# A change to a kernel

A Trainium2 kernel in raw Bass for eight cores. Each change is traced through the code before it is run; then its result is given, and at the end why.

## The inputs

From the reference program:

~~~python
D_MODEL = 4096
BATCH = 4
SEQ = 2048
DEPTH = 1
ATTN_WIDTH = D_MODEL // 2
CONV_WIDTH = D_MODEL - ATTN_WIDTH
MIX_WIDTH = ATTN_WIDTH + CONV_WIDTH
HEAD_DIM = 128
V_HEAD_DIM = 2 * HEAD_DIM
N_DIFF_HEADS = ATTN_WIDTH // V_HEAD_DIM
CONV_GROUP = 128
N_CONV_GROUPS = CONV_WIDTH // CONV_GROUP
CONV_TAPS = 31
ROPE_THETA = 500000.0
ROPE_DIM = HEAD_DIM // 4
D_FF = -(-8 * D_MODEL // (3 * 256)) * 256
Q_BLOCK = 128
Q_COLS = N_DIFF_HEADS * 2 * HEAD_DIM
K_COLS = N_DIFF_HEADS * 2 * HEAD_DIM
V_COLS = N_DIFF_HEADS * V_HEAD_DIM
GLU_COLS = 2 * CONV_WIDTH
N_IN = Q_COLS + K_COLS + V_COLS + GLU_COLS
DEEPNORM_ALPHA = (2 * DEPTH) ** 0.25
DEEPNORM_BETA = (8 * DEPTH) ** -0.25
LN_EPS = 1e-5
MAX_POS_OFFSET = 1024
kernel_name = 'hybrid_diffattn_conformer_deepnorm'
def setup_inputs(seed: int = 0) -> dict:
    key = jax.random.key(seed)
    ks = jax.random.split(key, 24)
    f32 = jnp.float32
    L, D, F = DEPTH, D_MODEL, D_FF
    def nrm(k, shape, scale):
        return jax.random.normal(k, shape, f32) * scale
    x = nrm(ks[0], (BATCH, SEQ, D), 1.0)
    offset = jax.random.randint(ks[1], (BATCH, 1), 0, MAX_POS_OFFSET, dtype=jnp.int32)
    positions = offset + jnp.arange(SEQ, dtype=jnp.int32)[None, :]
    w_in = nrm(ks[2], (L, D, N_IN), D ** -0.5)
    b_glu = nrm(ks[3], (L, GLU_COLS), 0.02)
    conv_w = nrm(ks[4], (L, CONV_TAPS, CONV_WIDTH), CONV_TAPS ** -0.5)
    conv_b = nrm(ks[5], (L, CONV_WIDTH), 0.02)
    conv_ln_g = 1.0 + nrm(ks[6], (L, CONV_WIDTH), 0.02)
    conv_ln_b = nrm(ks[7], (L, CONV_WIDTH), 0.02)
    lam_q1 = nrm(ks[8], (L, HEAD_DIM), 0.1)
    lam_k1 = nrm(ks[9], (L, HEAD_DIM), 0.1)
    lam_q2 = nrm(ks[10], (L, HEAD_DIM), 0.1)
    lam_k2 = nrm(ks[11], (L, HEAD_DIM), 0.1)
    subln_g = 1.0 + nrm(ks[12], (L, V_HEAD_DIM), 0.02)
    w_o = nrm(ks[13], (L, MIX_WIDTH, D), MIX_WIDTH ** -0.5 * DEEPNORM_BETA)
    ln1_g = 1.0 + nrm(ks[14], (L, D), 0.02)
    ln1_b = nrm(ks[15], (L, D), 0.02)
    w_gate = nrm(ks[16], (L, D, F), D ** -0.5)
    w_up = nrm(ks[17], (L, D, F), D ** -0.5)
    w_down = nrm(ks[18], (L, F, D), F ** -0.5 * DEEPNORM_BETA)
    ln2_g = 1.0 + nrm(ks[19], (L, D), 0.02)
    ln2_b = nrm(ks[20], (L, D), 0.02)
    return {'x': x, 'positions': positions, 'w_in': w_in, 'b_glu': b_glu,
            'conv_w': conv_w, 'conv_b': conv_b, 'conv_ln_g': conv_ln_g, 'conv_ln_b': conv_ln_b,
            'lam_q1': lam_q1, 'lam_k1': lam_k1, 'lam_q2': lam_q2, 'lam_k2': lam_k2,
            'subln_g': subln_g, 'w_o': w_o, 'ln1_g': ln1_g, 'ln1_b': ln1_b,
            'w_gate': w_gate, 'w_up': w_up, 'w_down': w_down, 'ln2_g': ln2_g, 'ln2_b': ln2_b}
~~~

## The kernel

This version passes the check below. Parts that the changes do not touch are left out, as marked.

~~~python
import itertools
import math
import numpy as np
import concourse.bass as bass
import concourse.mybir as mybir
from concourse.bass_utils import run_bass_kernel_spmd
F32 = mybir.dt.float32
BF16 = mybir.dt.bfloat16
I32 = mybir.dt.int32
AF = mybir.ActivationFunctionType
ALU = mybir.AluOpType
AX = mybir.AxisListType
D = 4096
S = 2048
B = 4
TA = 1088
TB = S - TA
# ... lines 18 to 20 left out
KS = 4
KL = 14
NS = (NFB - KL) // KS
NP1 = 8
ALPHA = 2.0 ** 0.25
# ... lines 26 to 30 left out
W_K = 16
# ... lines 32 to 56 left out
class Buf:
    __slots__ = ("name", "writer", "readers", "sem", "cnt", "tw", "tr", "we")
    def __init__(self, name):
        self.name = name
        self.writer = None
        self.readers = []
# ... lines 63 to 67 left out
class SemPool:
# ... lines 69 to 74 left out
    def get(self):
        if self.i == len(self.sems):
            self.sems.append(self.nc.alloc_semaphore(name=f"s{self.i}"))
# ... lines 78 to 81 left out
class Prog:
# ... lines 83 to 89 left out
        self.waited = {e: {} for e in self.eng}
# ... lines 91 to 95 left out
    def buf(self, name, dma=False):
        b = Buf(f"{name}#{self.nid}")
        self.nid += 1
        if dma:
            b.sem = self.sempool.get()
            self.dmabufs.append(b)
        return b
    def _waits(self, eng, toks):
# ... lines 104 to 108 left out
        for t in toks:
            if t is None:
                continue
            key, sem, val, src = t
# ... lines 113 to 118 left out
        for key, (sem, val) in best.items():
            w[key] = val
            out.append((sem, val))
# ... lines 122 to 136 left out
    def ready(self, reads, writes, eng="pe"):
# ... lines 138 to 143 left out
    def _time(self, eng, reads, writes, cost):
        t0 = max(self.clock[eng], self.ready(reads, writes, eng))
# ... lines 146 to 153 left out
    def op(self, eng, fn, reads=(), writes=(), cost=0.2):
        toks = self._deps(reads, writes)
        waits = self._waits(eng, toks)
        self.ecnt[eng] += 1
        tok = ("e_" + eng, self.esem[eng], self.ecnt[eng], eng)
        self.q[eng].append((waits, [fn], (self.esem[eng], 1)))
        self._time(eng, reads, writes, cost)
        self._update(tok, reads, writes)
    def snapshot(self):
        toks = []
        for e in COMPUTE:
            if self.ecnt[e]:
                toks.append(("e_" + e, self.esem[e], self.ecnt[e], "bar"))
        for b in self.dmabufs:
            if b.cnt:
                toks.append(("d_" + b.name, b.sem, b.cnt, "bar"))
        return toks
    def dma(self, queue, fns, reads, writes, owner, nbytes=0, extra=()):
        toks = self._deps(reads, writes) + list(extra)
        waits = self._waits(queue, toks)
        owner.cnt += 16 * len(fns)
        tok = ("d_" + owner.name, owner.sem, owner.cnt, "dma")
        self.q[queue].append((waits, list(fns), (owner.sem, 16)))
        t0 = max(self.clock[queue], self.ready(reads, writes, queue))
        self.clock[queue] = t0 + 0.1 * len(fns)
        if queue == "pool":
            d = max(self.dq.get(queue, 0.0), t0) + nbytes / 315e3
            t1 = d + 2.0
        else:
            d = max(self.dq.get(queue, 0.0), t0) + nbytes / 200e3
            t1 = d + 3.0
        self.dq[queue] = d
        for b in reads:
            b.tr = max(b.tr, t1)
        for b in writes:
            b.tw = t1
            b.tr = 0.0
            b.we = "dma"
        self._update(tok, reads, writes)
# ... lines 193 to 196 left out
    def fence(self, targets, toks=None):
        toks = self.snapshot() if toks is None else toks
        for e in targets:
            self.pending[e] = self.pending[e] + list(toks)
# ... lines 201 to 211 left out
def dvc(n):
    return (150.0 + 1.042 * n) * 1e-3
def acc_(n):
    return (190.0 + 0.834 * n) * 1e-3
class Mem:
# ... lines 217 to 219 left out
        self.cur = base
        self.top = top
    def at(self, name, shape, dt, off):
        n = int(np.prod(shape[1:])) * (2 if dt == BF16 else 4)
        assert off + n <= self.top, (self.tag, name, off, n, self.top)
        return self.nc.alloc_sbuf_tensor_at(self.tag + name, list(shape), dt, offset=off), (off + n + 31) // 32 * 32
    def new(self, name, shape, dt):
        t, self.cur = self.at(name, shape, dt, self.cur)
        return t
def build_variant(nc, P, env, kind):
    tag = "ab"[kind]
    T = TB if kind else TA
    XN = XB0 if kind else TA
    XO = TA - XB0 if kind else 0
    Q0 = TA if kind else 0
    KEYS = S if kind else TA
    G = T // 2
    NCH = 1 if G <= 512 else 2
    CW = G // NCH
    wst, xto, xtp, posb, cst, tmp, yt = (env[k] for k in ("wst", "xto", "xtp", "posb", "cst", "tmp", "yt"))
    kts, qts, vsd, cvd, mts, hsd, rsd, PS = (env[k] for k in ("kts", "qts", "vsd", "cvd", "mts", "hsd", "rsd", "PS"))
    M = Mem(nc, tag, (nc.sbuf_base + 63) // 64 * 64, nc.sbuf_top)
# ... lines 242 to 253 left out
    KR = [CSTb, SETb]
    SLOT0 = M.cur
    SL = [M.at(f"sl{i}", [128, 4096], BF16, SLOT0 + 8192 * i)[0] for i in range(8)]
    SLh = [[P.buf(f"sl{i}{h}", dma=True) for h in range(2)] for i in range(8)]
    XOFF = SLOT0 + 8 * 8192
    XSZ = max(32 * XN * 2, 32 * G * 4)
    ROFF = XOFF + XSZ
    assert XOFF + 32 * T * 4 <= nc.sbuf_top and 32 * T * 4 <= XSZ + 64 * G * 2 + 8192
    XT, xe = M.at("xt", [128, 32, XN], BF16, XOFF)
    XTg = [P.buf(f"xt{k}", dma=True) for k in range(8)]
    BK = [PS[:, 512 * i:512 * (i + 1)] for i in range(8)]
    BKb = [P.buf(f"bk{i}") for i in range(8)]
    class Ring:
# ... lines 267 to 271 left out
        def next(self):
            r = self.ids[self.i % len(self.ids)]
            self.i += 1
            return r
    ringsl = Ring(range(4))
    ringgl = Ring(range(4, 8))
    def slot_half(s, half, widx, src_half=None):
# ... lines 279 to 282 left out
    def load_slot(widx, ring=ringsl):
        s = ring.next()
        for half in range(2):
# ... lines 286 to 293 left out
    NVST = 4
    VST = [m1.new(f"vst{i}", [128, 256], BF16) for i in range(NVST)]
    VSTb = [P.buf(f"vst{i}", dma=True) for i in range(NVST)]
    if kind:
        COSP = m1.new("cosp", [128, 1024], F32)
        SINP = m1.new("sinp", [128, 1024], F32)
        COSPb = P.buf("cossinp")
        p2_start = m1.cur
    COS = m1.new("cos", [128, XN], F32)
    SIN = m1.new("sin", [128, XN], F32)
    COSb = P.buf("cossin")
    if not kind:
        p2_start = m1.cur
# ... lines 307 to 329 left out
    up = [SLh[i][h] for i in range(4) for h in range(2)]
    def sop(eng, fn, reads=(), writes=(), cost=1.2):
        P.op(eng, fn, reads=[CSTb, TMPb, SCRb] + list(reads), writes=[SCRb, SETb] + up + list(writes), cost=cost)
# ... lines 333 to 381 left out
    class Job:
# ... lines 383 to 388 left out
        def part(self, k0, k1):
# ... lines 390 to 399 left out
            rd = [XTg[g] for g in range(k0 // 4, (k1 + 3) // 4)]
# ... lines 401 to 440 left out
    def rope(b1, b2, x0, n, CO, SI, cb, dst, dlist, d0, scale):
        y1, y2 = stgi[0] % NSTG, (stgi[0] + 1) % NSTG
        stgi[0] += 2
        p1, p2 = BK[b1][:, 0:n], BK[b2][:, 0:n]
# ... lines 445 to 458 left out
    def qk(wbase, o, dram, dlist, chunks, CO, SI, cb, scale, ring, first=None, part=None):
        dst = dram[o]
# ... lines 461 to 485 left out
    def vpanel(h, tiles, ring, kmaj=False):
# ... lines 487 to 553 left out
    for half in range(2):
# ... lines 555 to 557 left out
        for _ in range(4):
# ... lines 559 to 568 left out
        if sum(2 for _ in js) >= 8:
            break
    for _ in kmajor([j for q in js for j in q[2:]]):
# ... lines 572 to 576 left out
        for _ in glu(g, gs[g], pre_done[g]):
            pump()
    ringp1 = Ring(range(4, 8))
# ... lines 580 to 599 left out
        for _ in ogen:
# ... lines 601 to 607 left out
        for _ in glu(g):
            pump()
    ringp1.ids = [0, 1, 5, 6, 7] if kind else [0, 1]
# ... lines 611 to 636 left out
    gview = lambda ap: ap.rearrange("p (c w) -> p c w", c=NCH)
    glslots = [SLh[i][h] for i in range(4, 8) for h in range(2)]
    def conv_ln():
        SB = [[2, 3], [6, 7]] if NCH == 2 else [[2], [4]]
        QB = [4, 5] if NCH == 2 else [3]
        def load(gi, g):
            P.dma("sp", [lambda e: e.dma_start(out=CV[:, g, :], in_=cvd[g, :, gi * G:(gi + 1) * G])], reads=[CVD[g]],
                  writes=[CVb[g]] + (glslots if gi == 0 else []), owner=CVb[g], nbytes=256 * G)
        def stats(gi, g):
            x = g % 2
            sb = SB[gi]
            yield ("until", P.ready([CVb[g]], [SQb[x]], "act"))
            P.op("act", lambda e: e.activation(out=SQ[x][:, :], in_=CV[:, g, :], func=AF.Square), reads=[CVb[g]], writes=[SQb[x]], cost=acc_(G))
            def fn(e):
                for c in range(NCH):
                    e.matmul(BK[sb[c]][:, 0:CW], lhsT=ONESC[:, :], rhs=CV[:, g, c * CW:(c + 1) * CW], start=(g == 0), stop=(g == 15))
                for c in range(NCH):
                    ins = e.matmul(BK[QB[c]][:, 0:CW], lhsT=ONESC[:, :], rhs=SQ[x][:, c * CW:(c + 1) * CW], start=(g == 0), stop=(g == 15))
                return ins
            rd, wr = [CVb[g], SQb[x]] + KR, [BKb[b] for b in sb + QB]
            yield rd, wr, lambda: P.op("pe", fn, reads=rd, writes=wr, cost=2 * mmc(G))
        def var(gi):
            sb = SB[gi]
            for c in range(NCH):
                cs = slice(c * CW, (c + 1) * CW)
                P.op("act", lambda e, c=c, cs=cs: e.activation(out=VAR[:, cs], in_=BK[sb[c]][:, 0:CW], func=AF.Square), reads=[BKb[sb[c]]], writes=[VARb], cost=acc_(CW))
                P.op("dve", lambda e, c=c, cs=cs: e.tensor_tensor(out=VAR[:, cs], in0=BK[QB[c]][:, 0:CW], in1=VAR[:, cs], op=ALU.subtract),
                     reads=[BKb[QB[c]], VARb], writes=[VARb], cost=dvc(CW))
            P.op("act", lambda e: e.activation(out=VAR[:, :], in_=VAR[:, :], func=AF.Sqrt, bias=EPSC[:, 0:1], scale=1.0), reads=[VARb] + KR, writes=[VARb], cost=acc_(G) + 1.4)
            P.op("dve", lambda e: e.reciprocal(out=VAR[:, :], in_=VAR[:, :]), reads=[VARb], writes=[VARb], cost=6.5e-3 * G)
        def norm(gi, g):
            x = g % 2
            sb = SB[gi]
            mean = PS[:, 512 * sb[0]:512 * (sb[-1] + 1)].rearrange("p (c w) -> p c w", c=NCH)[:, :, 0:CW]
            P.op("dve", lambda e: e.tensor_tensor(out=gview(YT[x][:, :]), in0=gview(CV[:, g, :]), in1=mean, op=ALU.subtract),
                 reads=[CVb[g]] + [BKb[b] for b in sb], writes=[YTb[x]], cost=dvc(G))
            P.op("dve", lambda e: e.tensor_tensor(out=YT[x][:, :], in0=YT[x][:, :], in1=VAR[:, :], op=ALU.mult),
                 reads=[YTb[x], VARb], writes=[YTb[x]], cost=dvc(G))
            P.op("act", lambda e: e.activation(out=MS[x][:, :], in_=YT[x][:, :], func=AF.Silu,
                                               scale=CST[:, C_CLNG + g:C_CLNG + g + 1], bias=CST[:, C_CLNB + g:C_CLNB + g + 1]),
                 reads=[YTb[x]] + KR, writes=[MSb[x]], cost=acc_(G) + 0.2)
            P.dma("sp", [lambda e: e.dma_start(out=mts[16 + g, :, gi * G:(gi + 1) * G], in_=MS[x][:, :])], reads=[MSb[x]], writes=[MTC[gi][g]], owner=MSb[x], nbytes=256 * G)
        ahead = 3
        for g in range(16 + ahead):
            if g < 16:
                while not conv_end[g]:
                    yield ("conv",)
                yield ("until", conv_end[g])
                load(0, g)
            if g >= ahead:
                yield from stats(0, g - ahead)
        yield None
        var(0)
        for g in range(16 + ahead):
            if g < 16:
                yield None
                norm(0, g)
                load(1, g)
            if g >= ahead:
                yield from stats(1, g - ahead)
        yield None
        var(1)
# ... lines 699 to 704 stand in the diff
        qe = min((q // 128 + 1) * 128, Q0 + T)
        qtiles.append((q, qe - q))
# ... lines 707 to 719 stand in the diff
    p3 = Mem(nc, tag + "p3", SLOT0 + 4 * 8192, SLOT0 + 8 * 8192)
    ER = [[p3.new(f"er{i}{m}", [128, 512], F32) for m in range(2)] for i in range(NEP)]
    PR_ = [p3.new(f"pr{i}", [128, 512], BF16) for i in range(NP_)]
# ... lines 723 to 728 stand in the diff
    PTb = [P.buf("pt") for _ in range(2)]
    SMn = ("nmx", "sum", "w", "lam", "f", "ss", "rs", "rr")
    SMb = [{n: P.buf(n) for n in SMn} for _ in range(4)]
    MTA = [P.buf(f"mta{h}") for h in range(8)]
    eri, pri, pti = [0], [0], [0]
    SPAIR = [2, 4]
    BT, BO = 6, 7
    loaded = set()
    held = [None, None]
    att_fence = [None]
    def head_load(h):
        if h in loaded or h > 7:
            return
        loaded.add(h)
# ... lines 743 to 745 left out
        def gather(dst, dram, n):
            fns = []
            for m in range(2):
                c = 2 * h + m
                o, j = c // 8, c % 8
                for r0, r1, s0 in ((0, 16, 16 * j), (16, 32, 128 + 16 * j), (32, 128, 256 + 96 * j)):
                    fns.append(lambda e, m=m, o=o, r0=r0, r1=r1, s0=s0: e.dma_start(out=dst[r0:r1, m, 0:n], in_=dram[o, s0:s0 + r1 - r0, 0:n]))
            return fns
        o = h // 4
        P.dma("sp", gather(QTH[x], qts, T), reads=QD[o], writes=[QTHb[x]], owner=QTHb[x], nbytes=512 * T, extra=ex)
        P.dma("sp", gather(KTH[x], kts, KEYS), reads=KD[o], writes=[KTHb[x]], owner=KTHb[x], nbytes=512 * KEYS, extra=ex)
        nf = KEYS // 128
        fns = [lambda e, i=i: e.dma_start(out=VH[x][:, i:i + 8, :], in_=vsd[h, 128 * i:128 * (i + 8), :].rearrange("(t p) c -> p t c", p=128))
               for i in range(0, nf, 8)]
        if KEYS % 128:
            fns.append(lambda e: e.dma_start(out=VH[x][0:KEYS % 128, nf, :], in_=vsd[h, 128 * nf:KEYS, :]))
        P.dma("sp", fns, reads=VD[h], writes=[VHb[x]], owner=VHb[x], nbytes=512 * KEYS, extra=ex)
    class Step:
        def __init__(self, h, i, idx):
            self.h, self.x = h, h % 2
            self.qs, self.nq = qtiles[i]
            self.q0 = self.qs - Q0
# ... lines 768 to 777 left out
        def qk(self, ci, p):
# ... lines 779 to 781 left out
            rd, wr = [QTHb[x], KTHb[x]] + KR, [BKb[bk], BKb[bk + 1]]
            def emit():
                diag = c0 <= self.dk0 < c0 + w
                for m in range(2):
                    def fn(e, m=m):
                        ins = e.matmul(BK[bk + m][0:nq, 0:w], lhsT=QTH[x][:, m, self.q0:self.q0 + nq], rhs=KTH[x][:, m, c0:c0 + w],
                                       start=True, stop=not diag)
                        if diag:
                            dw = self.kend - self.dk0
                            off = self.qs - self.dk0
                            ins = e.matmul(BK[bk + m][0:nq, self.dk0 - c0:self.kend - c0], lhsT=IDENT[:, off:off + nq], rhs=MASK[:, 0:dw],
                                           start=False, stop=True)
                        return ins
                    P.op("pe", fn, reads=rd, writes=[BKb[bk + m]], cost=mmc(w) + (0.08 if diag else 0))
# ... lines 796 to 814 left out
        def factors(self):
# ... lines 816 to 818 left out
            mm = sm[0:nq, 32:34]
# ... lines 820 to 851 left out
        def tr(self, ci):
# ... lines 853 to 856 left out
            rd, wr = [PRb[pr]] + KR, [BKb[BT]]
            def emit():
                def fn(e):
                    for j in range(nj):
                        kw = min(128, w - 128 * j)
                        ins = e.matmul(BK[BT][0:kw, j * 128:j * 128 + nq], lhsT=PR_[pr][0:nq, j * 128:j * 128 + kw], rhs=IDENT[0:nq, 0:nq],
                                       start=True, stop=True)
                    return ins
                P.op("pe", fn, reads=rd, writes=wr, cost=nj * 0.081)
            return rd, wr, emit
        def trout(self, ci):
# ... lines 868 to 874 left out
            src = BK[BT][0:kw, 0:nj * 128].rearrange("p (j q) -> p j q", j=nj)[:, :, 0:nq]
            P.op("act", lambda e: e.activation(out=PT[pt][0:kw, 0:nj, 0:nq], in_=src, func=AF.Copy),
                 reads=[BKb[BT]], writes=[PTb[pt]], cost=acc_(nj * nq))
        def pv(self, ci):
            x, nq = self.x, self.nq
            c0, w = self.chunks[ci]
            assert held[x] == self.h
# ... lines 882 to 884 left out
            rd, wr = [PTb[pt], VHb[x]], [BKb[BO]]
            def emit():
                def fn(e):
                    for j in range(nj):
                        kw = min(128, w - 128 * j)
                        ins = e.matmul(BK[BO][0:nq, 0:256], lhsT=PT[pt][0:kw, j, 0:nq], rhs=VH[x][0:kw, c0 // 128 + j, :],
                                       start=(ci == 0 and j == 0), stop=(lastc and j == nj - 1))
                    return ins
                P.op("pe", fn, reads=rd, writes=wr, cost=nj * mmc(256))
            return rd, wr, emit
        def post_a(self):
            nq, sm, sb, y = self.nq, self.sm, self.sb, self.y
            P.op("act", lambda e: e.activation(out=OC[y][0:nq, :], in_=BK[BO][0:nq, 0:256], func=AF.Copy),
                 reads=[BKb[BO]], writes=[OCb[y]], cost=acc_(256))
        def post_b(self):
            nq, sm, sb, y = self.nq, self.sm, self.sb, self.y
            P.op("act", lambda e: e.activation(out=ON[y][0:nq, :], in_=OC[y][0:nq, :], func=AF.Square, accum_out=sm[0:nq, 36:37]),
                 reads=[OCb[y]], writes=[ONb[y], sb["ss"]], cost=acc_(256) + 0.2)
# ... lines 903 to 908 left out
        def post_d(self):
            nq, sm, sb, y = self.nq, self.sm, self.sb, self.y
            P.op("dve", lambda e: e.scalar_tensor_tensor(out=ON[y][0:nq, :], in0=OC[y][0:nq, :], scalar=sm[0:nq, 38:39], in1=G8[0:nq, :],
                                                         op0=ALU.mult, op1=ALU.mult),
                 reads=[OCb[y], sb["rr"]] + KR, writes=[ONb[y]], cost=dvc(256) + 0.06)
        def ot(self):
            nq, y = self.nq, self.y
            rd, wr = [ONb[y]] + KR, [BKb[BT]]
            def emit():
                def fn(e):
                    for c in range(2):
                        ins = e.matmul(BK[BT][:, c * 128:c * 128 + nq], lhsT=ON[y][0:nq, c * 128:(c + 1) * 128], rhs=IDENT[0:nq, 0:nq],
                                       start=True, stop=True)
                    return ins
                P.op("pe", fn, reads=rd, writes=wr, cost=0.162)
# ... lines 924 to 936 stand in the diff
        work = []
        idx = 0
        for h in range(8):
            for i in range(len(qtiles)):
                st = Step(h, i, idx)
                idx += 1
                work += [(st, ci) for ci in range(len(st.chunks))]
# ... lines 944 to 949 stand in the diff
            p, er = slot % 2, slot % NEP
            if cur:
                if ci == 0 and st.q0 == 0:
                    if not has(st.h):
                        yield ("need", st.h)
                    head_load(st.h)
# ... lines 956 to 961 stand in the diff
                yield t.ot()
                t.otout()
            fa, facs = facs, None
            if fa:
                for f in fa[1][0]:
                    f()
            if cur:
                st.mx(ci, p)
            tq, trq = trq, []
            for t, c in tq:
                yield t.tr(c)
            if fa:
                for f in fa[1][1]:
                    f()
            nq_, norm = norm, []
            for t, stage in nq_:
                (t.post_a, t.post_b, t.post_c)[stage]()
                if stage < 2:
                    norm.append((t, stage + 1))
                else:
                    t.post_d()
                    otq.append(t)
            for t, c in pvq:
                yield t.pv(c)
                if c == len(t.chunks) - 1:
                    norm.append((t, 0))
            pvq = []
            if cur:
                st.exp(ci, p, er)
            for t, c in tq:
                t.trout(c)
                pvq.append((t, c))
            n = 0
            while comb and (n == 0 or len(comb) > 4):
                t, c = comb.pop(0)
                t.combine(c)
                trq.append((t, c))
                n += 1
                if n == 1 and len(comb) <= 4:
                    break
            if fa:
                for f in fa[1][2]:
                    f()
                comb += [(fa[0], c) for c in range(len(fa[0].chunks))]
# ... lines 1006 to 1060 stand in the diff
            self.bufs = [BKb[b] for b in banks]
            self.ap = PS[:, 512 * banks[0]:512 * (banks[-1] + 1)].rearrange("p (c w) -> p c w", c=NCH)[:, :, 0:CW]
        def mm(self, c):
            return BK[self.banks[c]][:, 0:CW]
    class Units:
        def __init__(self, groups):
            self.u = [Unit(g) for g in groups]
            self.i = 0
            self.pin = set()
        def next(self):
            while True:
                k = self.i % len(self.u)
                self.i += 1
                if k not in self.pin:
# ... lines 1075 to 1081 stand in the diff
        if nxt[0] is None:
            for r in fl[0]:
                nxt[0] = r
                break
            else:
                nxt[0] = False
        return nxt[0]
    def fill_step():
        if not fill_peek():
            return False
        nxt[0] = None
        fill_peek()
        return True
    def weave(gen):
        for ms in gen:
            if ms is None:
# ... lines 1098 to 1107 left out
            if ms[0] == "until":
                while P.clock["pe"] < ms[1] and fill_step():
                    pass
# ... lines 1111 to 1115 left out
            rd, wr, emit = ms
            while True:
                pe = P.clock["pe"]
                ra = P.ready(rd, wr)
# ... lines 1120 to 1127 left out
    if kind:
        while fill_step():
            pass
        ringp1.ids = list(range(8))
        for _ in vpanel(7, own_v, ringp1, kmaj=True):
            pass
        first = [load_slot(W_K + i) for i in range(4)]
        for _ in load_x(xtp, 1024):
            pass
        for _ in qk(W_K, 0, kts, KD[0], prev_k, COSP, SINP, COSPb, 1.0, ringp1, first):
            pass
        done.add(("pk", 0))
        ringp1.ids = [0, 1]
# ... lines 1141 to 1143 left out
    P.fence(("act", "dve"), att_fence[0])
    weave(attention())
    while fill_step():
        pass
    ringsl.ids = list(range(5))
    snap3 = P.snapshot()
    S0 = SLOT0 + 5 * 8192
    GB = (G * 4 + 31) // 32 * 32
    f0 = S0
    XRES, AST, SQC = [None] * 2, [None] * 2, [None] * 2
    for i in range(2):
        XRES[i], f0 = M.at(f"xres{i}", [128, G], F32, f0)
        AST[i], f0 = M.at(f"ast{i}", [128, G], F32, f0)
    SUMV, f0 = M.at("sumv", [128, G], F32, f0)
    SQV, f0 = M.at("sqv", [128, G], F32, f0)
    LTMP, f0 = M.at("ltmp", [128, G], F32, f0)
    HRB = KS * T * 2
    HR0 = SLOT0 + 4 * 8192
    RS0 = HR0 + 2 * HRB
    E0 = RS0 + 2 * T * 4
    assert f0 <= E0
    HID = [None] * 2
    for i in range(2):
        SQC[i], E0 = M.at(f"sqc{i}", [128, G], F32, E0)
        HID[i], E0 = M.at(f"hid{i}", [128, G], BF16, E0)
    assert E0 <= SLOT0 + 8 * 8192
    XRESb = [P.buf("xres", dma=True) for _ in range(2)]
    ASTb = [P.buf("ast", dma=True) for _ in range(2)]
# ... lines 1172 to 1178 stand in the diff
    def ln_accum(dc, A, Ab):
        x = dc % 2
        SU, SV, SC = ln["SUMV"], ln["SQV"], ln["SQC"]
        SUb, SVb, SCb = ln["SUMVb"], ln["SQVb"], ln["SQCb"]
        if dc == 0:
            P.op("dve", lambda e: e.tensor_copy(out=SU[:, :], in_=A), reads=[Ab], writes=[SUb], cost=dvc(G / 2))
            P.op("act", lambda e: e.activation(out=SV[:, :], in_=A, func=AF.Square), reads=[Ab], writes=[SVb], cost=acc_(G))
        else:
            P.op("dve", lambda e: e.tensor_tensor(out=SU[:, :], in0=SU[:, :], in1=A, op=ALU.add), reads=[Ab, SUb], writes=[SUb], cost=dvc(G))
            P.op("act", lambda e: e.activation(out=SC[x][:, :], in_=A, func=AF.Square), reads=[Ab], writes=[SCb[x]], cost=acc_(G))
            P.op("dve", lambda e: e.tensor_tensor(out=SV[:, :], in0=SV[:, :], in1=SC[x][:, :], op=ALU.add), reads=[SCb[x], SVb], writes=[SVb], cost=dvc(G))
    def ln_mm(u, src, rd):
        def fn(e):
            for c in range(NCH):
                ins = e.matmul(u.mm(c), lhsT=ONESF[:, :], rhs=src[:, c * CW:(c + 1) * CW], start=True, stop=True)
            return ins
        P.op("pe", fn, reads=rd + KR, writes=u.bufs, cost=4 * mmc(G))
    def ln_stats():
        us, uq = UN.next(), UN.next()
        LT, LTb = ln["LTMP"], ln["LSTb"]
        ln_mm(us, ln["SUMV"], [ln["SUMVb"]])
        ln_mm(uq, ln["SQV"], [ln["SQVb"]])
        P.op("act", lambda e: e.activation(out=GV(LT), in_=us.ap, func=AF.Square), reads=us.bufs, writes=[LTb], cost=acc_(G))
        P.op("dve", lambda e: e.tensor_tensor(out=GV(LT), in0=uq.ap, in1=GV(LT), op=ALU.subtract), reads=uq.bufs + [LTb], writes=[LTb], cost=dvc(G))
        P.op("act", lambda e: e.activation(out=LT[:, :], in_=LT[:, :], func=AF.Sqrt, bias=EPSC[:, 0:1], scale=1.0), reads=[LTb] + KR, writes=[LTb], cost=acc_(G) + 1.4)
        P.op("dve", lambda e: e.reciprocal(out=uq.ap, in_=GV(LT)), reads=[LTb], writes=uq.bufs, cost=6.5e-3 * G)
        UN.pin = {UN.u.index(us), UN.u.index(uq)}
        return us, uq
    def ln_norm(A, Ab, us, uq):
# ... lines 1208 to 1214 stand in the diff
        ln_norm(A, ACCb[dc], us, uq)
        P.op("act", lambda e: e.activation(out=HB[gi][:, dc, :], in_=A, func=AF.Identity, scale=CST[:, C_LN1G + dc:C_LN1G + dc + 1],
                                           bias=CST[:, C_LN1B + dc:C_LN1B + dc + 1]), reads=[ACCb[dc]] + KR, writes=[HBb[gi][dc]], cost=acc_(G) + 0.2)
        P.op("act", lambda e: e.activation(out=AST[x][:, :], in_=A, func=AF.Identity, scale=AG1[:, dc:dc + 1], bias=AB1[:, dc:dc + 1]),
             reads=[ACCb[dc]] + KR, writes=[ASTb[x]], cost=acc_(G) + 0.2)
        P.dma("act", [lambda e: e.dma_start(out=rsd[dc, :, gi * G:(gi + 1) * G], in_=AST[x][:, :])], reads=[ASTb[x]], writes=[RSD[gi][dc]], owner=ASTb[x], nbytes=512 * G)
    def xres_load(dc, gi):
        x = dc % 2
        t0 = XO + gi * G
        P.dma("sp", [lambda e: e.dma_start(out=XRES[x][:, :], in_=xres_src[:, dc, t0:t0 + G])], reads=[], writes=[XRESb[x]], owner=XRESb[x], nbytes=512 * G)
    def wo_chunk(dc, gi):
        s = load_slot(W_O + dc)
        x = dc % 2
        if dc == 0:
            xres_load(0, gi)
        if dc < 31:
            xres_load(dc + 1, gi)
        u = UN.next()
        def fn(e):
            for kc in range(32):
                for c in range(NCH):
                    ins = e.matmul(u.mm(c), lhsT=SL[s][:, kc * 128:(kc + 1) * 128], rhs=HB[gi][:, mpos(kc), c * CW:(c + 1) * CW], start=(kc == 0), stop=(kc == 31))
            return ins
        P.op("pe", fn, reads=HBb[gi] + SLh[s], writes=u.bufs, cost=32 * NCH * mmc(CW))
        P.op("dve", lambda e: e.scalar_tensor_tensor(out=gview(ACC[:, dc, :]), in0=GV(XRES[x]), scalar=ALPHA, in1=u.ap, op0=ALU.mult, op1=ALU.add),
             reads=[XRESb[x]] + u.bufs, writes=[ACCb[dc]], cost=dvc(G))
        ln_accum(dc, ACC[:, dc, :], ACCb[dc])
    HSD = [[P.buf("hsd") for _ in range(NFB)] for _ in range(2)]
    hidi = [0]
    def GU(fb, groups):
        sg_, su = load_slot(W_GT + fb), load_slot(W_UP + fb)
        for gi in groups:
            ug, uu = UN.next(), UN.next()
            x = hidi[0] % 2
            hidi[0] += 1
            for s, u in ((sg_, ug), (su, uu)):
                for c in range(NCH):
                    def fn(e, s=s, u=u, c=c, gi=gi):
                        for kc in range(32):
                            ins = e.matmul(u.mm(c), lhsT=SL[s][:, kc * 128:(kc + 1) * 128], rhs=HB[gi][:, kc, c * CW:(c + 1) * CW], start=(kc == 0), stop=(kc == 31))
                        return ins
                    P.op("pe", fn, reads=HBb[gi] + SLh[s], writes=u.bufs, cost=32 * mmc(CW))
            P.op("act", lambda e, x=x, ug=ug: e.activation(out=GV(SQC[x]), in_=ug.ap, func=AF.Silu), reads=ug.bufs, writes=[SQCb[x]], cost=acc_(G))
            P.op("dve", lambda e, x=x, uu=uu: e.tensor_tensor(out=GV(HID[x]), in0=GV(SQC[x]), in1=uu.ap, op=ALU.mult),
# ... lines 1259 to 1273 stand in the diff
    us, uq = ln_stats()
    for k in range(NP1 - 1):
        for dc in range(32 * k // (NP1 - 1), 32 * (k + 1) // (NP1 - 1)):
            ln1_chunk(dc, us, uq, 1)
        GU(k + 1, [0])
    UN.pin = set()
    for fb in range(NP1):
        GU(fb, [1])
    NB = 2 * NCH
    YA, _ = M.at("ya", [128, 32, T], F32, XOFF)
    YAb = [P.buf(f"ya{i}") for i in range(32)]
    HR = [M.at(f"hr{i}", [128, KS, T], BF16, HR0 + HRB * i)[0] for i in range(2)]
    HRb = [P.buf(f"hr{i}", dma=True) for i in range(2)]
    YD = [P.buf(f"yd{q}", dma=True) for q in range(4)]
    bview = lambda ap: ap.rearrange("p (c w) -> p c w", c=NB)
    lnold = SLh[4] + XRESb + ASTb + [SUMVb, SQVb, LSTb]
    wide = [list(range(i, i + NB)) for i in range(0, 8, NB)]
    wi = [0]
    def hid_load(sp):
        P.dma("sp", [lambda e, fi=fi: e.dma_start(out=HR[sp % 2][:, fi, :], in_=hsd[KS * sp + fi, :, :][:, 0:T]) for fi in range(KS)],
              reads=[HSD[gi][KS * sp + fi] for gi in range(2) for fi in range(KS)], writes=[HRb[sp % 2]] + (lnold if sp < 2 else []), owner=HRb[sp % 2],
              nbytes=KS * 256 * T)
    def res_load(q):
        d0 = 8 * q
        old = ACCb if q < 2 else HBb[0] + HBb[1]
        P.dma("sp", [lambda e: e.dma_start(out=YA[:, d0:d0 + 8, :], in_=rsd[d0:d0 + 8, :, 0:T].rearrange("c p t -> p c t"))],
              reads=[RSD[gi][dc] for gi in range(2) for dc in range(d0, d0 + 8)], writes=YAb[d0:d0 + 8] + old, owner=YD[q], nbytes=8 * 512 * T)
# ... lines 1301 to 1309 left out
    order = [(sp, q) for h in range(2) for sp in range(2) for q in range(2 * h, 2 * h + 2)] + [(sp, q) for sp in range(2, NS) for q in range(4)]
    for sp, q in order:
        for _ in range(1):
            s = load_slot(W_DW + 4 * sp + q)
            for dcl in range(8):
                dc = 8 * q + dcl
                banks = wide[wi[0] % len(wide)]
                wi[0] += 1
                def fn(e, banks=banks, s=s, dcl=dcl, sp=sp):
                    for c in range(NB):
                        for fi in range(KS):
                            ins = e.matmul(BK[banks[c]][:, 0:CW], lhsT=SL[s][:, (dcl * KS + fi) * 128:(dcl * KS + fi + 1) * 128],
                                           rhs=HR[sp % 2][:, fi, c * CW:(c + 1) * CW], start=(fi == 0), stop=(fi == KS - 1))
                    return ins
                P.op("pe", fn, reads=[HRb[sp % 2], SLh[s][dcl // 4]], writes=[BKb[b] for b in banks], cost=KS * NB * mmc(CW))
                src = PS[:, 512 * banks[0]:512 * (banks[-1] + 1)].rearrange("p (c w) -> p c w", c=NB)[:, :, 0:CW]
                y = bview(YA[:, dc, :])
                P.op("dve", lambda e, src=src, y=y: e.tensor_tensor(out=y, in0=y, in1=src, op=ALU.add),
                     reads=[YAb[dc]] + [BKb[b] for b in banks], writes=[YAb[dc]], cost=dvc(T))
        if q == 3 and sp + 2 < NS:
            hid_load(sp + 2)
    HF0 = [RS0, HR0]
    HF = [M.at(f"hf{i}", [128, KL, G], BF16, HF0[i])[0] for i in range(2)]
    assert HF0[0] + KL * G * 2 <= SLOT0 + 8 * 8192 and KL * G * 2 <= 2 * HRB
    HFb = [P.buf(f"hf{i}", dma=True) for i in range(2)]
    WP = [M.at(f"wp{i}", [128, KL * 128], BF16, SLOT0 + 4096 * i)[0] for i in range(4)]
    WPb = [P.buf(f"wp{i}", dma=True) for i in range(4)]
    e0 = SLOT0 + 2 * 8192
# ... lines 1338 to 1345 left out
    ln.update(SUMV=T2["s"], SQV=T2["v"], LTMP=T2["l"], SQC=[T2["c0"], T2["c1"]], SUMVb=P.buf("s2"), SQVb=P.buf("v2"), LSTb=P.buf("l2"),
              SQCb=[P.buf("c2") for _ in range(2)])
    for gi in range(2):
        k0 = KS * NS
# ... lines 1350 to 1355 left out
        dc, x = n % 32, n % 4
# ... lines 1357 to 1369 left out
        gi, dc, x = n // 32, n % 32, n % 4
# ... lines 1371 to 1388 left out
    for dc in range(32):
        ln2_chunk(dc, us, uq, 1)
    P.barrier()
def build_program():
    nc = bass.Bass("TRN2", target_bir_lowering=False)
    dr = lambda n, s, dt, kind: nc.dram_tensor(n, s, dt, kind=kind).ap()
    env = dict(
        wst=dr("wst", [NSLOT * 128, 4096], F32, "ExternalInput"),
        xto=dr("xto", [D, TA], F32, "ExternalInput"),
# ... lines 1398 to 1401 left out
        kind=dr("kind", [1, 16], I32, "ExternalInput"),
# ... lines 1403 to 1408 left out
        rsd=dr("rsd", [32, 128, TA], F32, "Internal"),
        mts=dr("mts", [32, 128, TA], BF16, "Internal"),
        PS=nc.alloc_psum_tensor("ps", [128, 4096], F32),
# ... lines 1412 to 1414 left out
    for kind in range(2):
        pool.rewind()
        P = Prog(nc, pool)
# ... lines 1418 to 1465 left out
    for dc in range(32):
# ... lines 1467 to 1470 left out
    for sp in range(NS):
# ... lines 1472 to 1479 left out
def prep_inputs(inp):
# ... lines 1481 to 1500 left out
    for b in range(B):
        posb = np.ascontiguousarray(np.broadcast_to(pos[b][None, :], (128, S)))
        for kind in range(2):
            xto = np.zeros((D, TA), dtype=np.float32)
# ... lines 1505 to 1522 left out
~~~

## The check

Each version is built for the chip and then run in the instruction-level simulator with its race detector on. The run must end, and the outputs must be finite and agree with the reference within bounds. A version can fail by a data race, a semaphore race, a deadlock, NaN or inf, wrong values, a read of memory that it has not written, or a refusal by the build. The simulator fills memory that was never written with NaN and refuses most reads of bytes that still belong to an earlier tile. The race detector takes semaphore waits and drains, with what follows from them, as order. Queue order serves between TensorE's matmuls and transposes, except in the row-tile case below; on another engine it does not order a compute instruction's write after an earlier compute instruction's read, whatever the distance. It also counts as data races, when nothing orders them, two engines on one PSUM bank and 32-partition quadrant, reads included; two matmuls from different row tiles of one tiling mode into one bank and quadrant; and two Pool instructions in which different Q7 cores both read or both write the same 16 partitions, the cores being counted from each operand's start partition. A wait on an engine's compute instruction covers its earlier compute instructions. Most reads of SBUF or PSUM bytes last written under another tensor's name are refused, padding included.

## Change 1, to the kernel above

~~~diff
--- before.py
+++ after.py
@@ -699,6 +699,16 @@
         for g in range(16):
             yield None
             norm(1, g)
+    HB = [M.at(f"hb{i}", [128, 32, G], BF16, ROFF + 64 * G * i)[0] for i in range(2)]
+    ACC, _ = M.at("acc", [128, 32, G], F32, XOFF)
+    HBb = [[P.buf(f"hb{i}{k}") for k in range(32)] for i in range(2)]
+    MHd = [P.buf("mhd", dma=True) for _ in range(3)]
+    ACCb = [P.buf(f"acc{i}") for i in range(32)]
+    NXP = 6 if kind else 2
+    XRESPb = [P.buf("xresp", dma=True) for _ in range(NXP)]
+    RSD = [[P.buf("rsd") for _ in range(32)] for _ in range(2)]
+    mpos = lambda kc: (kc - 16) % 32
+    xres_src = xto.rearrange("(c p) t -> p c t", p=128)
     qtiles = []
     q = Q0
     while q < Q0 + T:
@@ -707,13 +717,18 @@
         q = qe
     NKT = -(-KEYS // 128)
     p2 = Mem(nc, tag + "p2", p2_start, nc.sbuf_top)
-    QTH = [p2.new(f"qth{i}", [128, 2, T], BF16) for i in range(2)]
-    KTH = [p2.new(f"kth{i}", [128, 2, KEYS], BF16) for i in range(2)]
-    VH = [p2.new(f"vh{i}", [128, NKT, 256], BF16) for i in range(2)]
-    MST = [p2.new(f"mst{i}", [128, 2, T], BF16) for i in range(2)]
+    QTH, KTH, VH, MST = [], [], [], []
+    for i in range(2):
+        QTH.append(p2.new(f"qth{i}", [128, 2, T], BF16))
+        KTH.append(p2.new(f"kth{i}", [128, 2, KEYS], BF16))
+        VH.append(p2.new(f"vh{i}", [128, NKT, 256], BF16))
+        MST.append(p2.new(f"mst{i}", [128, 2, T], BF16))
+    assert p2.cur - p2_start >= 0 and ROFF + 64 * G <= p2_start + 4 * T + 4 * KEYS + 512 * NKT + 4 * T
     ON = [p2.new(f"on{i}", [128, 256], BF16) for i in range(2)]
     SMALL = [p2.new(f"small{i}", [128, 40], F32) for i in range(4)]
     XRESP = [p2.new(f"xresp{i}", [128, G], F32) for i in range(2)]
+    if kind:
+        XRESP += [M.at(f"xresp{2 + i}", [128, G], F32, o)[0] for i, o in enumerate(SLOT0 + 3 * 8192 + 4 * G * k for k in range(4))]
     NEP, NP_ = 7, 3
     PT = [p2.new(f"pt{i}", [128, 4, 128], BF16) for i in range(2)]
     OC = [None, p2.new("oc1", [128, 256], F32)]
@@ -723,6 +738,7 @@
     OC[0] = p3.new("oc0", [128, 256], F32)
     OCb = [P.buf(f"oc{i}") for i in range(2)]
     QTHb, KTHb, VHb, MSTb = ([P.buf(n, dma=True) for _ in range(2)] for n in ("qth", "kth", "vh", "mst"))
+    set0 = [QTHb[0], KTHb[0], VHb[0], MSTb[0]]
     ONb = [P.buf("on") for _ in range(2)]
     ERb = [[P.buf("er") for _ in range(2)] for _ in range(NEP)]
     PRb = [P.buf("pr") for _ in range(NP_)]
@@ -924,13 +940,23 @@
             return rd, wr, emit
         def otout(self):
             nq, y, z = self.nq, self.y, self.h % 2
-            src = BK[BT][:, 0:256].rearrange("p (c q) -> p c q", c=2)[:, :, 0:nq]
-            P.op("act", lambda e: e.activation(out=MST[z][:, :, self.q0:self.q0 + nq], in_=src, func=AF.Copy),
-                 reads=[BKb[BT]], writes=[MSTb[z]], cost=acc_(256))
+            view = BK[BT][:, 0:256].rearrange("p (c q) -> p c q", c=2)
+            n0 = min(max(G - self.q0, 0), nq) if self.h == 7 else 0
+            if n0:
+                k0 = mpos(14)
+                P.op("act", lambda e: e.activation(out=HB[0][:, k0:k0 + 2, self.q0:self.q0 + n0], in_=view[:, :, 0:n0], func=AF.Copy),
+                     reads=[BKb[BT]], writes=HBb[0][k0:k0 + 2] + set0, cost=acc_(2 * n0))
+            if n0 < nq:
+                P.op("act", lambda e: e.activation(out=MST[z][:, :, self.q0 + n0:self.q0 + nq], in_=view[:, :, n0:nq], func=AF.Copy),
+                     reads=[BKb[BT]], writes=[MSTb[z]], cost=acc_(2 * (nq - n0)))
             if self.last:
                 h = self.h
-                P.dma("sp", [lambda e: e.dma_start(out=mts[2 * h:2 * h + 2, :, 0:T].rearrange("c d t -> d c t"), in_=MST[z][:, :, :])],
+                t0 = G if h == 7 else 0
+                P.dma("sp", [lambda e: e.dma_start(out=mts[2 * h:2 * h + 2, :, t0:T].rearrange("c d t -> d c t"), in_=MST[z][:, :, t0:T])],
                       reads=[MSTb[z]], writes=[MTA[h]], owner=MSTb[z], nbytes=512 * T)
+    def mix_early():
+        P.dma("sp", [lambda e, q=q: e.dma_start(out=HB[0][:, mpos(q):mpos(q) + 7, :], in_=mts[q:q + 7, :, 0:G].rearrange("c p t -> p c t")) for q in (0, 7)],
+              reads=MTA[0:7], writes=[HBb[0][mpos(k)] for k in range(14)] + set0 + VSTb + [COSPb if kind else COSb], owner=MHd[0], nbytes=14 * 256 * G)
     need = {h: [("pk", h // 4), ("pv", h)] if kind else [("k", h // 4), ("v", h), ("q", h // 4)] for h in range(8)}
     has = lambda h: all(n in done for n in need.get(h, []))
     def attention():
@@ -944,6 +970,7 @@
         comb, trq, pvq, norm, otq = [], [], [], [], []
         facs = None
         slot = since = 0
+        early = [False]
         while slot < len(work) or comb or trq or pvq or norm or otq or facs:
             cur = work[slot] if slot < len(work) else None
             st, ci = cur if cur else (None, None)
@@ -956,6 +983,9 @@
                 since = since + 1 if st.q0 or ci else 0
                 if since >= 8 and st.h < 7 and has(st.h + 1):
                     head_load(st.h + 1)
+                if st.h == 7 and since >= 8 and MTA[6].writer is not None and not early[0]:
+                    early[0] = True
+                    mix_early()
                 yield st.qk(ci, p)
             oq, otq = otq, []
             for t in oq:
@@ -1006,55 +1036,63 @@
             if cur and ci == len(st.chunks) - 1:
                 facs = (st, st.factors())
             slot += 1
-    HB = [M.at(f"hb{i}", [128, 32, G], BF16, ROFF + 64 * G * i)[0] for i in range(2)]
-    ACC, _ = M.at("acc", [128, 32, G], F32, XOFF)
-    HBb = [[P.buf(f"hb{i}{k}") for k in range(32)] for i in range(2)]
-    MHd = [P.buf("mhd", dma=True) for _ in range(2)]
-    ACCb = [P.buf(f"acc{i}") for i in range(32)]
-    XRESPb = [P.buf("xresp", dma=True) for _ in range(2)]
-    mpos = lambda kc: (kc - 16) % 32
-    xres_src = xto.rearrange("(c p) t -> p c t", p=128)
-    def mix_load(half, gi, over=()):
+    def mix_load(half, gi, over=(), place=None):
         tsl = slice(gi * G, (gi + 1) * G)
         k0 = 16 * half
+        hb = gi if place is None else place
         rd = MTC[gi] if half else MTA
-        P.dma("sp", [lambda e, q=q: e.dma_start(out=HB[gi][:, mpos(k0 + 4 * q):mpos(k0 + 4 * q) + 4, :], in_=mts[k0 + 4 * q:k0 + 4 * q + 4, :, tsl].rearrange("c p t -> p c t"))
-                     for q in range(4)], reads=rd, writes=[HBb[gi][mpos(k)] for k in range(k0, k0 + 16)] + list(over), owner=MHd[gi], nbytes=16 * 256 * G)
-    def wo_half(gi, half, units, XR, XRb, first):
-        tsl = slice(gi * G, (gi + 1) * G)
+        P.dma("sp", [lambda e, q=q: e.dma_start(out=HB[hb][:, mpos(k0 + 4 * q):mpos(k0 + 4 * q) + 4, :], in_=mts[k0 + 4 * q:k0 + 4 * q + 4, :, tsl].rearrange("c p t -> p c t"))
+                     for q in range(4)], reads=rd, writes=[HBb[hb][mpos(k)] for k in range(k0, k0 + 16)] + list(over), owner=MHd[1 + hb], nbytes=16 * 256 * G)
+    def wo_half(gi, half, units, XR, XRb, mode):
         k0 = 16 * half
+        hb = gi if mode == "second" else 0
         s = None
         for dc in range(32):
             if dc % 2 == 0:
                 s = ringsl.next()
             hh = dc % 2
+            x = dc % len(XR)
             slot_half(s, hh, W_O + dc, half)
-            if first:
-                x = dc % 2
-                P.dma("sp", [lambda e, x=x, dc=dc: e.dma_start(out=XR[x][:, :], in_=xres_src[:, dc, XO + tsl.start:XO + tsl.stop])], reads=[], writes=[XRb[x]], owner=XRb[x],
-                      nbytes=512 * G)
-            banks = [units.next() for _ in range(NCH)] if first else None
-            u = None if first else units.next()
+            if mode != "second":
+                ah = 4 if len(XR) > 2 else 1
+                for d in (range(ah + 1) if dc == 0 else (dc + ah,) if dc + ah < 32 else ()):
+                    y, t0 = d % len(XR), XO + gi * G
+                    P.dma("sp", [lambda e, y=y, d=d, t0=t0: e.dma_start(out=XR[y][:, :], in_=xres_src[:, d, t0:t0 + G])], reads=[], writes=[XRb[y]] + (SLh[3] if kind and 2 <= d < 6 and mode == "first" else []), owner=XRb[y], nbytes=512 * G)
+            elif gi:
+                if dc == 0:
+                    part_load(0)
+                if dc < 31:
+                    part_load(dc + 1)
+            woven = mode != "second"
+            banks = [units.next() for _ in range(NCH)] if woven else None
+            u = None if woven else units.next()
             for c in range(NCH):
-                out, ob = (BK[banks[c]][:, 0:CW], [BKb[banks[c]]]) if first else (u.mm(c), u.bufs)
+                out, ob = (BK[banks[c]][:, 0:CW], [BKb[banks[c]]]) if woven else (u.mm(c), u.bufs)
                 for k1 in range(0, 16, 4):
-                    rd = [SLh[s][hh]] + [HBb[gi][mpos(k0 + k)] for k in range(k1, k1 + 4)]
+                    rd = [SLh[s][hh]] + [HBb[hb][mpos(k0 + k)] for k in range(k1, k1 + 4)]
                     yield rd, ob
                     def fn(e, out=out, s=s, hh=hh, k1=k1, c=c):
                         for k in range(k1, k1 + 4):
                             ins = e.matmul(out, lhsT=SL[s][:, hh * 2048 + k * 128:hh * 2048 + (k + 1) * 128],
-                                           rhs=HB[gi][:, mpos(k0 + k), c * CW:(c + 1) * CW], start=(k == 0), stop=(k == 15))
+                                           rhs=HB[hb][:, mpos(k0 + k), c * CW:(c + 1) * CW], start=(k == 0), stop=(k == 15))
                         return ins
                     P.op("pe", fn, reads=rd, writes=ob, cost=4 * mmc(CW))
-                if first:
+                if woven:
                     cs = slice(c * CW, (c + 1) * CW)
-                    P.op("dve", lambda e, x=x, cs=cs, out=out, dc=dc: e.scalar_tensor_tensor(out=ACC[:, dc, cs], in0=XR[x][:, cs], scalar=ALPHA, in1=out,
-                                                                                      op0=ALU.mult, op1=ALU.add),
-                         reads=[XRb[x]] + ob, writes=[ACCb[dc]], cost=dvc(CW))
-            if not first:
+                    dst, db = (ACC[:, dc, cs], ACCb[dc]) if mode == "first" else (XR[x][:, cs], XRb[x])
+                    P.op("dve", lambda e, x=x, cs=cs, out=out, dst=dst: e.scalar_tensor_tensor(out=dst, in0=XR[x][:, cs], scalar=ALPHA, in1=out,
+                                                                                              op0=ALU.mult, op1=ALU.add),
+                         reads=[XRb[x]] + ob, writes=[db], cost=dvc(CW))
+            if mode == "memory":
+                P.dma("sp", [lambda e, x=x, dc=dc: e.dma_start(out=rsd[dc, :, G:2 * G], in_=XR[x][:, :])], reads=[XRb[x]], writes=[RSD[1][dc]], owner=XRb[x], nbytes=512 * G)
+            if mode == "second":
                 a = gview(ACC[:, dc, :])
-                P.op("dve", lambda e, a=a, u=u: e.tensor_tensor(out=a, in0=a, in1=u.ap, op=ALU.add), reads=[ACCb[dc]] + u.bufs, writes=[ACCb[dc]], cost=dvc(G))
+                i0, ib = (gview(XR[x][:, :]), [XRb[x]]) if gi else (a, [ACCb[dc]])
+                P.op("dve", lambda e, a=a, u=u, i0=i0: e.tensor_tensor(out=a, in0=i0, in1=u.ap, op=ALU.add), reads=ib + u.bufs, writes=[ACCb[dc]], cost=dvc(G))
                 ln_accum(dc, ACC[:, dc, :], ACCb[dc])
+    def part_load(dc):
+        x = dc % 2
+        P.dma("sp", [lambda e: e.dma_start(out=XRES[x][:, :], in_=rsd[dc, :, G:2 * G])], reads=[RSD[1][dc]], writes=[XRESb[x]], owner=XRESb[x], nbytes=512 * G)
     class Unit:
         def __init__(self, banks):
             self.banks = banks
@@ -1075,7 +1113,12 @@
                     return self.u[k]
     def wo_pre():
         mix_load(1, 0, RTb + STGb + VSTb + [COSPb if kind else COSb])
-        yield from wo_half(0, 1, ringp1, XRESP, XRESPb, True)
+        if kind:
+            ringsl.ids = [0, 1, 2]
+        yield from wo_half(0, 1, ringp1, XRESP, XRESPb, "first")
+        if kind:
+            mix_load(1, 1, place=0)
+            yield from wo_half(1, 1, ringp1, XRESP, XRESPb, "memory")
     fl = [itertools.chain(ogen, () if kind else wo_pre())]
     nxt = [None]
     def fill_peek():
@@ -1172,7 +1215,10 @@
     SQCb = [P.buf("sqc") for _ in range(2)]
     HIDb = [P.buf("hid", dma=True) for _ in range(2)]
     SUMVb, SQVb, LSTb = P.buf("sumv"), P.buf("sqv"), P.buf("lst")
-    P.fence(("act", "dve", "sp", "pool"), snap3)
+    P.fence(("act", "dve", "sp"), snap3)
+    for h in range(2):
+        SLh[4][h].readers += snap3
+        SLh[3][h].readers += [t for b in XRESPb for t in [b.writer] + b.readers]
     UN = Units([[i] for i in range(8)] if NCH == 1 else [[2 * i, 2 * i + 1] for i in range(4)])
     GV = lambda t: gview(t[:, :])
     ln = dict(SUMV=SUMV, SQV=SQV, LTMP=LTMP, SQC=SQC, SUMVb=SUMVb, SQVb=SQVb, LSTb=LSTb, SQCb=SQCb)
@@ -1208,7 +1254,6 @@
         a = gview(A)
         P.op("dve", lambda e: e.tensor_tensor(out=a, in0=a, in1=us.ap, op=ALU.subtract), reads=[Ab] + us.bufs, writes=[Ab], cost=dvc(G))
         P.op("dve", lambda e: e.tensor_tensor(out=a, in0=a, in1=uq.ap, op=ALU.mult), reads=[Ab] + uq.bufs, writes=[Ab], cost=dvc(G))
-    RSD = [[P.buf("rsd") for _ in range(32)] for _ in range(2)]
     def ln1_chunk(dc, us, uq, gi):
         x = dc % 2
         A = ACC[:, dc, :]
@@ -1259,15 +1304,23 @@
                  reads=[SQCb[x]] + uu.bufs, writes=[HIDb[x]], cost=dvc(G))
             P.dma("sp", [lambda e, x=x, gi=gi: e.dma_start(out=hsd[fb, :, gi * G:(gi + 1) * G], in_=HID[x][:, :])], reads=[HIDb[x]], writes=[HSD[gi][fb]], owner=HIDb[x],
                   nbytes=256 * G)
-    mix_load(0, 0)
-    mix_load(1, 1)
+    if not kind:
+        mix_load(1, 1)
     mix_load(0, 1)
-    for _ in wo_half(0, 0, UN, XRES, XRESb, False):
+    for _ in wo_half(0, 0, UN, XRES, XRESb, "second"):
         pass
     us, uq = ln_stats()
+    second = wo_half(1, 0, UN, XRES, XRESb, "second") if kind else None
     for dc in range(32):
         ln1_chunk(dc, us, uq, 0)
-        wo_chunk(dc, 1)
+        if kind:
+            for _ in range(4 * NCH):
+                next(second)
+        else:
+            wo_chunk(dc, 1)
+    if kind:
+        for _ in second:
+            pass
     UN.pin = set()
     ringsl.ids = list(range(4))
     GU(0, [0])
~~~

### Trace

1. Hunks in order.
 - HB, ACC, HBb, MHd (now 3), XRESPb (6 for kind 1), RSD and mpos move up.
 - p2 interleaves QTH, KTH, VH and MST per set. Kind 1 gains four XRESP tiles in slot 3's bytes.
 - `set0` names the buffers of set 0.
 - `otout` splits head 7 between HB[0] and MST. `mix_early` loads HB[0] chunks 16..29 during head 7.
 - `mix_load` gains `place`. `wo_half` gains the modes first, memory and second; `part_load` is new.
 - `wo_pre` for kind 1 sets ring ids [0,1,2] and adds a "memory" pass.
 - The snap3 fence drops pool, and SLh[3] and SLh[4] get extra readers.
 - The tail interleaves the second group's "second" generator with ln1_chunk.

2. Does HB[0] stay inside set 0? Kind 0: G=544, so HB[0] is 34816 bytes with its upper half starting at ROFF+17408. Set 0 is 4352+4352+4608+4352=17664 bytes. Kind 1: HB[0] is 30720 bytes and set 0 is 3840+8192+8192+3840=24064. The first m1 line is not printed, so p2_start cannot be formed exactly, but the new assert states exactly `ROFF + 64 * G <= p2_start + ...`. Under that bound no byte of set 1, ON, SMALL or XRESP is touched. Total p2 size is only reordered.

3. Is set 0 dead when `mix_early` is emitted? Head 7 uses x=1 and head 6 uses x=0. The call requires `MTA[6].writer is not None`, set in head 6's last otout, after its last qk, pv and ot. The DMA lists `set0` as writes, so it waits on PE's readers of QTH/KTH/VH and on the MST[0] store. `head_load(8)` returns. VSTb and COSb/COSPb are also listed. RT and STG are not: in the old kernel mix_load(1,0) took the lower half over RT/STG/VST/COS; whether either reaches the upper half is not printed. Head 7 needs its K panel first, and head_load on the same sp queue waits on KD's writers, which are the panel's stores. No unordered access is shown.

4. Is `mix_early` certain to be issued? Kind 0: nine query tiles with 1,1,1,1,2,2,2,2,3 chunks make 15 slots per head. Number head 7's slots from 0. Head 6's last tile gets its factors in slot 0, combines in 1, 2, 3, last tr in 4, last pv in 5, post_a/b/c in 6, 7, 8, and ot in 9. MTA[6] gets its writer in slot 9, and the test in slot 10 sees since=10≥8. Slots 10..14 remain. Kind 1: tiles of 64 and seven of 128 rows, four with 3 chunks and four with 4, make 28 slots; the last tile has one chunk more and still ends near slot 10. The load is issued.

5. Are HB[0] chunks complete? mix_early covers mpos(0..6)=16..22 and mpos(7..13)=23..29. Head 7 gives mpos(14)=30 and 31. Kind 0 tile q0=512: n0=min(32,128)=32, MST gets 544..640; later tiles have n0=0. Kind 1 tile q0=448: n0=32. Columns 0..G-1 all land in HB[0], and the store takes `MST[z][:, :, t0:T]` with t0=G, every column written. mix_load(0,1) reads mts from G on, matching. ACT reading PSUM and writing bf16 SBUF is legal. Both copies list BKb[BT]; the HB copies list set0, so they follow the early DMA or the set's readers.

6. Extra XRESP tiles: 4·1920=7680 bytes, below 8192, so inside slot 3. Could a weight load meet them? `ringsl.ids = [0, 1, 2]` is set before wo_half. The first loads d=2..5 list `SLh[3]`, waiting on any matmul still reading it. d=8 reuses tile 2 under XRESPb[2]. After attention, SLh[3].readers gets each tile's writer and readers; in "memory" mode the last reader is the rsd store. A slot 3 load therefore waits for it. The generator order in lines 1141-1143 is not printed, so a later ringsl user cannot be excluded by reading alone.

7. Prefetch with six tiles, ah=4: dc=0 loads 0..4; dc=10 loads 14 into tile 2, last used by dc=8, whose DVE op and store were already emitted; dc=27 loads 31; later none. With two tiles, ah=1: dc=0 loads 0 and 1, dc=1 loads 2 into tile 0 after dc=0's DVE. Load and store of one tile share a semaphore, but each waits for the other through DVE or WAR, so only one is in flight.

8. Does dropping pool from the fence expose bytes? Slots 0..2 are guarded by SLh. Slot 4 held p3 tiles: `SLh[4][h].readers += snap3` closes it. Slots 5..7 are not in `range(5)`, and XRES, AST and the LN tiles there are written by sp, act and dve, which stay fenced.

9. HB[0] lower half, kind 1: mix_load(1,1,place=0) rewrites chunks 0..15 and waits for the "first" matmuls through HBb[0]. "memory" reads hb=0; "second" with gi=0 reads mpos(0..15)=16..31 of HB[0]; gi=1 reads HB[1] 16..31 from mix_load(0,1). All four half-sums are counted: conv group 1 plus ALPHA·x goes through rsd and returns by part_load as in0. Kind 0 still loads both halves of HB[1] for wo_chunk.

10. Semaphores: could a wait be met by other increments? MHd[2] in kind 0 has two loads in flight, values 64 and 128. wo_chunk reads all of HBb[1], and `best` keeps one value per key, so it needs the final one. MHd[1]'s second load waits on matmuls that waited for the first. MHd[0] has one user, total 32. A DMA count is trusted only at its full value, as the Trainium skill's DMA page demands.

11. The interleave, kind 1, NCH=1: four `next` per dc. In dc=0 they stop at k1=12, before the last matmul. In dc=1, ln1_chunk(1) is emitted first, then the next call emits the matmul and the DVE write of ACC[0], after ln1_chunk(0). A middle trip is alike; the trailing loop finishes dc=31. The pinned units keep us and uq; six remain. SUMV's overwrite waits for the ln_mm read. part_load(dc+1) is emitted after dc-1's DVE read of the same tile. ln1's later rsd store for gi=1 writes RSD[1][dc], so it waits for part_load.

12. Deadlock: each dependency, including the snap3 tokens, names an earlier emission, so in-order queues cannot form a cycle. Added semaphores: one MHd and four XRESPb in kind 1; the total is not printed.

13. No fault was found. The riskiest access is mix_early's DMA over live attention memory, closed by `+ set0 + VSTb` and the MTA[6] test; next is slot 3, closed by the SLh[3] entries. Unprinted ring use in kind 1 leaves some doubt. The forecast is a pass.

Verdict before the run: it passes the check (chance of passing: 80 in 100).

### Result

The version passed the check. It also gave the right result on a Trainium2 chip.

## Why change 1 passed

A near version failed with a data race:

~~~text
RaceCondition: Single-core race (core 0)
WRITE(bxresp2_247) without proper synchronization with prior op WRITE(bhb0_228) that updates s59 to 16, but this WRITE only waited on s59 >= 0. Both are SDMA packets (numbered per (queue, engine) ring, over the whole run, in the order their producers registered them): prior is packets on HWDGE queue of SP (qSPDynamicHW) engines 0,1,2,3,4,5,6,7,8,9,10,11,12,13,14,15 (#307 on engine 0); current is packets on HWDGE queue of SP (qSPDynamicHW) engines 0,1,2,3,4,5,6,7,8,9,10,11,12,13,14,15 (#310 on engine 0): same ring (engine 0), but no packet from #307 up to (not including) #310 carries DMB or WB, [cut]
[cut]
~~~

From that version to this one (the hunks that bear on the fault; one other is left out):

~~~diff
--- before.py
+++ after.py
@@ -729,7 +729,5 @@
     XRESP = [p2.new(f"xresp{i}", [128, G], F32) for i in range(2)]
     if kind:
-        assert p2_start - ROFF >= 36 * G
-        XRESP += [M.at(f"xresp{2 + i}", [128, G], F32, o)[0] for i, o in enumerate((ROFF + 32 * G, XOFF + 128 * G, XOFF + 132 * G))]
-        assert 136 * G <= 64 * XN
+        XRESP += [M.at(f"xresp{2 + i}", [128, G], F32, o)[0] for i, o in enumerate(SLOT0 + 3 * 8192 + 4 * G * k for k in range(4))]
     NEP, NP_ = 7, 3
     PT = [p2.new(f"pt{i}", [128, 4, 128], BF16) for i in range(2)]
@@ -1057,8 +1055,8 @@
             slot_half(s, hh, W_O + dc, half)
             if mode != "second":
-                ah = 3 if len(XR) > 2 else 1
+                ah = 4 if len(XR) > 2 else 1
                 for d in (range(ah + 1) if dc == 0 else (dc + ah,) if dc + ah < 32 else ()):
                     y, t0 = d % len(XR), XO + gi * G
-                    P.dma("sp", [lambda e, y=y, d=d, t0=t0: e.dma_start(out=XR[y][:, :], in_=xres_src[:, d, t0:t0 + G])], reads=[], writes=[XRb[y]] + (XTg if kind and d < 5 else []), owner=XRb[y], nbytes=512 * G)
+                    P.dma("sp", [lambda e, y=y, d=d, t0=t0: e.dma_start(out=XR[y][:, :], in_=xres_src[:, d, t0:t0 + G])], reads=[], writes=[XRb[y]] + (SLh[3] if kind and 2 <= d < 6 and mode == "first" else []), owner=XRb[y], nbytes=512 * G)
             elif gi:
                 if dc == 0:
@@ -1116,4 +1114,6 @@
     def wo_pre():
         mix_load(1, 0, RTb + STGb + VSTb + [COSPb if kind else COSb])
+        if kind:
+            ringsl.ids = [0, 1, 2]
         yield from wo_half(0, 1, ringp1, XRESP, XRESPb, "first")
         if kind:
@@ -1216,5 +1216,8 @@
     HIDb = [P.buf("hid", dma=True) for _ in range(2)]
     SUMVb, SQVb, LSTb = P.buf("sumv"), P.buf("sqv"), P.buf("lst")
-    P.fence(("act", "dve", "sp", "pool"), snap3)
+    P.fence(("act", "dve", "sp"), snap3)
+    for h in range(2):
+        SLh[4][h].readers += snap3
+        SLh[3][h].readers += [t for b in XRESPb for t in [b.writer] + b.readers]
     UN = Units([[i] for i in range(8)] if NCH == 1 else [[2 * i, 2 * i + 1] for i in range(4)])
     GV = lambda t: gview(t[:, :])
~~~

The place most easily broken was the home of the four added kind-1 XRESP tiles. `HB[0]` starts at ROFF with 2·G bytes per chunk, and `mix_early` fills its chunks 16 to 29 while head 7 is still running and the Wo filler may be loading XRESP.

The near version put `xresp2` at `ROFF + 32 * G`. It is 4·G bytes long, so it covered exactly chunks 16 and 17. Its loads listed only `XRb[y]` and, for `d < 5`, `XTg`, never `HBb[0]`. The message names the write of `bxresp2` against a write of `bhb0` that takes s59 to 16. In the printed code that can only be `mix_early`'s first copy (chunks 16 to 22); mix_load's first copy into the lower half covers chunks 0 to 3. Both ran on SP's rings. By the Trainium skill's DMA page, one ring or queue does not order two writes; only the completion semaphore does. An order alone would not have kept both contents either.

Here the tiles start at `SLOT0 + 3 * 8192`: 4·1920 = 7680 of 8192 bytes, outside HB. `ringsl.ids = [0, 1, 2]` and `SLh[3]` in the first loads' writes guard entry; the added `SLh[3][h].readers` guard the slot's reuse.

The near version's effect on a chip: not run.

The trace in hindsight. Steps 2, 3 and 6 decided it: HB[0] reaches no p2 tile that is still in use, and the extra XRESP tiles sit in slot 3 under SLh[3]. Recounted: 17664 and 24064 bytes for set 0, 15 and 28 slots, 7680 bytes in slot 3, and the test at slot 10 for kind 0.

Steps 2, 3, 4, 6, 10 and 12 touch left-out lines: the first m1 lines, RT and STG placement, the chunk lists of `Step`, lines 1141-1143, the body of `_waits`, and the semaphore total. The pass settles these for the simulator, and the chip gave the right result. Step 13 ranked slot 3 second, although the near version's race was over where those tiles lay.

To carry over. When a change starts a load earlier into a region and also finds new homes for prefetch tiles, work out the byte range of each, check that no two hold live data in the same bytes, and check that any later reuse of bytes waits for the earlier DMA, through a buffer that both list as a write, through added readers or through a fence, since one DMA queue does not order two writes.
